# A change to a kernel

A Trainium2 kernel in raw Bass. Each change is traced through the code before it is run; then its result is given, and at the end why.

## The inputs

From the reference program:

~~~python
D_MODEL = 1024
BATCH = 1
SEQ = 256
DEPTH = 2
F32 = jnp.float32
N_EVEN = (DEPTH + 1) // 2
N_ODD = DEPTH // 2
EPS = 1e-6
ROPE_THETA = 500000.0
HG_DIM = 128
HG_WIDTH = D_MODEL // 2
HG_HEADS = HG_WIDTH // HG_DIM
HG_CHUNK = 64
NSA_HD = 64
NSA_WIDTH = D_MODEL // 2
NSA_HEADS = NSA_WIDTH // NSA_HD
NSA_KV = 2
CMP_LEN = 32
CMP_STRIDE = 16
CMP_HIDDEN = 256
SEL_LEN = 64
SEL_TOPN = 8
NSA_WINDOW = 512
NSA_QBLOCK = 64
FORCE_BONUS = 1e4
SWA_HD = 64
SWA_HEADS = D_MODEL // SWA_HD
SWA_KV = 2
SWA_WINDOW = 128
SWA_QBLOCK = 128
N_GROUPS = 4
EXP_PER_GROUP = 8
N_EXPERTS = N_GROUPS * EXP_PER_GROUP
TOP_K = 2
EXPERT_FF = 512
MOE_BLOCK = 256
EV_PROJ = 4 * HG_WIDTH + NSA_WIDTH + 6 * NSA_KV * NSA_HD + 3 * NSA_HEADS
OD_PROJ = SWA_HEADS * SWA_HD + 2 * SWA_KV * SWA_HD
kernel_name = 'hybrid_hgrn2_nsa_swa_hmoe'
~~~

The reference program's inputs, by name, type and shape:

~~~text
x: float32 [1, 256, 1024]
ev_norm: float32 [1, 1024]
ev_w_in: float32 [1, 1024, 3352]
hg_lb_logits: float32 [2, 512]
hg_out_gain: float32 [1, 128]
nsa_q_gain: float32 [1, 64]
nsa_k_gain: float32 [1, 3, 64]
nsa_cmp_pe: float32 [1, 2, 32, 64]
nsa_cmp_w1: float32 [1, 2, 2048, 256]
nsa_cmp_w2: float32 [1, 2, 256, 64]
ev_w_out: float32 [1, 1024, 1024]
od_norm: float32 [1, 1024]
od_w_in: float32 [1, 1024, 1280]
swa_q_gain: float32 [1, 64]
swa_k_gain: float32 [1, 64]
swa_sinks: float32 [1, 16]
od_w_out: float32 [1, 1024, 1024]
moe_norm: float32 [2, 1024]
moe_w_grp: float32 [2, 1024, 4]
moe_b_grp: float32 [2, 4]
moe_w_exp: float32 [2, 1024, 32]
moe_b_exp: float32 [2, 32]
moe_w_gate: float32 [2, 32, 1024, 512]
moe_w_up: float32 [2, 32, 1024, 512]
moe_w_down: float32 [2, 32, 512, 1024]
~~~

## The kernel

This version passes the check below. Parts that the changes do not touch are left out, as marked.

~~~python
from contextlib import ExitStack
import numpy as np
import concourse.bass as bass
from concourse import mybir
P = 128
S = 256
TT = S // P
D = 1024
KD = D // P
EPS = 1e-6
HG_H, HG_D = 4, 128
HGW = HG_H * HG_D
HD = 64
NH, NG = 8, 2
CMP_LEN, CMP_STRIDE, CMP_HID = 32, 16, 256
NCMP = S // CMP_STRIDE - CMP_LEN // CMP_STRIDE + 1
# ... lines 17 to 19 left out
CAP = 32
QE = 4
# ... lines 22 to 39 left out
NEG = -1.0e30
# ... lines 41 to 49 left out
    at, out = 0, {}
# ... lines 51 to 64 left out
def build(nc, weights, small, table, x_in, xT_in, out):
    F, I32, U32 = mybir.dt.float32, mybir.dt.int32, mybir.dt.uint32
    ALU, ACT, AX = mybir.AluOpType, mybir.ActivationFunctionType, mybir.AxisListType
    ctx = ExitStack()
    with ctx:
        def sb(name, shape, dt=F):
            return ctx.enter_context(nc.sbuf_tensor(name, shape, dt))
        def sem(name):
            return ctx.enter_context(nc.semaphore(name))
# ... lines 74 to 78 left out
        probT = sb("probT", [P, 2, 1024])
# ... lines 80 to 87 left out
        hT = side[2][:, 0:2048].rearrange("p (k t) -> p k t", k=KD)
        prob = side[2][:, 2048:4096].rearrange("p (b c) -> p b c", b=2)
        at = 0
        def piece(shape, names, **sizes):
            nonlocal at
            n = int(np.prod(shape))
# ... lines 94 to 100 stand in the diff
        kcT = piece([2, 2, 16], "g j n", g=2, j=2)
        assert at <= CW
        scr = sb("scr", [P, TT * 12 * HD])
        gate = sb("gate", [P, TT, NH, 3])
# ... lines 105 to 109 left out
        PS = ctx.enter_context(nc.psum_tensor("PS", [P, 8, 512], F))
        cat = xn
# ... lines 112 to 117 left out
        decay = prob[:, 0, :]
        mixed = prob[:, 1, :]
        hv = cat[:, :, 0:HGW]
        hgate = hk[:, :, :].rearrange("p h t -> p (h t)").rearrange("p (a n) -> p a n", a=TT)
# ... lines 122 to 128 stand in the diff
        hidden_parts = scr[:, 1280:1536]
        squares = xn[:, 1, 512:1024]
        qT_free = qT[:, NH // 2:, :].rearrange("p a t -> p (a t)")
        vbd = qT_free[:, 0:512].rearrange("p (g h d) -> p g h d", g=2, h=4)
        pcT = qT_free[:, 512:1024].rearrange("p (g a t) -> p g a t", g=2, a=TT)
        flat = heads[:, :, :, :].rearrange("p a h d -> p (a h d)")
        kcd = flat[0:16, 768:1024].rearrange("p (g r d) -> p g r d", g=2, r=2)
        pc = flat[:, 1024:1280].rearrange("p (a h n) -> p a h n", a=TT, h=NH)
# ... lines 137 to 149 left out
        def tb(name, parts=P):
            return TB[0:parts, TABLE[name][0]:TABLE[name][1]]
        ident = tb("id")
        ST, _ = columns([("ssq", 2), ("var", 2), ("rs", 2), ("nt", 8), ("eps", 1), ("lbm", 4), ("lbe", 8),
# ... lines 154 to 158 left out
        def s(name, parts=P):
            return st[0:parts, ST[name][0]:ST[name][1]]
# ... lines 161 to 168 left out
        chunk_done = sem("chunk_done")
        zeroed = sem("zeroed")
# ... lines 171 to 177 left out
        hq_ready, gates_read = sem("hq_ready"), sem("gates_read")
# ... lines 179 to 181 left out
        hv_ready, hgate_ready, hgate_gained = sem("hv_ready"), sem("hgate_ready"), sem("hgate_gained")
# ... lines 183 to 185 left out
        head_sq, head_ssq, head_rs, heads_ready = (sem("head_sq"), sem("head_ssq"), sem("head_rs"),
# ... lines 187 to 189 left out
        blocks_ready, cmp_parts, cmp_hid, cmp_gelu = (sem("blocks_ready"), sem("cmp_parts"), sem("cmp_hid"),
                                                      sem("cmp_gelu"))
# ... lines 192 to 204 stand in the diff
        m_pick, m_pickw_turned, m_pickT = sem("m_pick"), sem("m_pickw_turned"), sem("m_pickT")
        m_gathered, m_gatherT = sem("m_gathered"), sem("m_gatherT")
# ... lines 207 to 213 left out
        units = even_units + odd_units
        U1 = len(even_units)
# ... lines 216 to 221 left out
        G1 = len(even_groups)
        def key_slot(u, h):
            layer, b = units[u][0:2]
            return 2 * b + h // 4 if layer == 0 else h // 8
        def width(u):
            return P if units[u][2] == 0 else S
# ... lines 228 to 235 stand in the diff
            def first_piece(h):
                a, b = h * CW // HG_H, (h + 1) * CW // HG_H
# ... lines 238 to 309 left out
        def _(pool):
            pool.memset(s("eps"), EPS).then_inc(zeroed, 1)
            pool.wait_ge(zeroed, 1)
            pool.memset(scT[:, :, :, :], 0.0).then_inc(zeroed, 1)
            pool.wait_ge(zeroed, 2)
            pool.memset(lrest, 0.0).then_inc(zeroed, 1)
            pool.wait_ge(zeroed, 3)
            pool.memset(kT_lo[64:P, :, :], 0.0).then_inc(zeroed, 1)
# ... lines 318 to 333 stand in the diff
                m = 1 << (lv - 1)
                a = lsum.rearrange("p h (n b m) -> p (h n) b m", b=2, m=m)
                r = lrest.rearrange("p h (n b m) -> p (h n) b m", b=2, m=m)
                nb = HG_H * S // (2 * m)
                pool.wait_ge(decay_ready, lv)
                pool.tensor_tensor(r[:, :, 0, :], r[:, :, 0, :], a[:, :, 1, m - 1:m].broadcast_to([P, nb, m]),
                                   ALU.add).then_inc(pool_step, 1)
                n += 1
                pool.wait_ge(pool_step, n)
                pool.tensor_tensor(a[:, :, 1, :], a[:, :, 1, :], a[:, :, 0, m - 1:m].broadcast_to([P, nb, m]),
                                   ALU.add).then_inc(sums_ready, 1)
                pool.wait_ge(sums_ready, lv)
            for t in range(TT):
                pool.wait_ge(hgate_ready, t + 1)
                pool.tensor_tensor(hgate[:, t, :].rearrange("p (h d) -> p h d", h=HG_H),
                                   hgate[:, t, :].rearrange("p (h d) -> p h d", h=HG_H),
                                   sm("hgg").unsqueeze(1).broadcast_to([P, HG_H, HG_D]),
# ... lines 351 to 360 stand in the diff
                pe.wait_ge(w_landed[even_slot(c)], 16 * (c // NRING + 1))
# ... lines 362 to 384 left out
            def project(w, bank, t, n, ks=range(KD)):
                for k in ks:
                    mm = pe.matmul(PS[:, bank, 0:n], hT[:, k, t * P:(t + 1) * P], w[:, k, 0:n],
                                   start=(k == 0), stop=(k == KD - 1))
                return mm
# ... lines 390 to 420 left out
            def scores(u):
                if u >= 1:
                    pe.wait_ge(masked, u)
                _, _, t, h0, n = units[u]
                for j in range(n):
                    h = h0 + j
                    kT = kT_hi if h % 2 else kT_lo
                    mm = pe.matmul(scores_at(u, j), qT[:, h // 2, t * P:(t + 1) * P],
# ... lines 429 to 435 stand in the diff
                    mm = pe.transpose(PS[:, 2 + c // 4, (c % 4) * P:(c % 4 + 1) * P],
# ... lines 437 to 453 stand in the diff
                pe.wait_ge(heads_ready, q + 1)
                for p_ in range(4):
                    mm = pe.transpose(PS[:, bank, p_ * P:(p_ + 1) * P],
                                      heads[:, t, lo + 2 * p_:lo + 2 * p_ + 2, :].rearrange("p a d -> p (a d)"), ident)
                mm.then_inc(q_turned, 1)
            def turn_keys(layer):
                ks, kb = (4, 2) if layer == 0 else (2, 0)
                pe.wait_ge(heads_ready, TT if layer == 0 else G1 + TT)
                for k in range(ks):
                    for t in range(TT):
                        mm = pe.transpose(PS[:, kb + k // 2, (k % 2) * S + t * P:(k % 2) * S + (t + 1) * P],
                                          kdup[:, t, k, :, :].rearrange("p a d -> p (a d)"), ident)
                mm.then_inc(k_turned, 1)
            def keys_read(layer):
# ... lines 468 to 486 stand in the diff
                return project(w, groups[q][4], groups[q][0], n)
            def project_first():
                w = ring[:, 0, :].rearrange("p (h k n) -> p h k n", h=HG_H, k=KD)
# ... lines 490 to 595 left out
            pe.wait_ge(hv_ready, 2)
# ... lines 597 to 623 stand in the diff
                    o = PS[:, 6 + t, h * P:(h + 1) * P]
                    if t == 1:
# ... lines 626 to 647 stand in the diff
                for k in range(KD):
                    mm = pe.matmul(PS[:, 7 if n else 5, 0:256], hT[:, k, P:2 * P], w[:, k, at:at + 256],
                                   start=(k == 0), stop=(k == KD - 1))
                mm.then_inc(chunk_done if n else quarter_done, 1)
            def turn_last(u, n):
                pe.wait_ge(x_ready, 5 * (u // 2) + 4 + n)
                for k in (4 + 2 * n, 5 + 2 * n):
                    tr = pe.transpose(PS[:, 0 if n else 3, (k % 2) * P:(k % 2 + 1) * P],
                                      x[:, 1, k * P:(k + 1) * P], ident)
                tr.then_inc(last_turned if n else hT_turned, 1)
# ... lines 658 to 751 left out
            end0 = experts(0, 0)
# ... lines 753 to 759 left out
            heads_of(w, G1, 256).then_inc(heads_projected, 1)
            heads_of(w, G1 + 1, 256).then_inc(chunk_done, 1)
            wq0 = cols(odd_landed(1, end0))
            heads_of(wq0, G1 + 2, 512).then_inc(heads_projected, 1)
            wq1 = cols(odd_landed(2, end0))
# ... lines 765 to 805 stand in the diff
        def _(act):
            steps = [0]
            def link(ins):
                steps[0] += 1
                ins.then_inc(act_step, 1)
                act.wait_ge(act_step, steps[0])
            def banks(b, n):
                return PS[:, b:b + n, :].rearrange("p b c -> p (b c)")
            def rsqrt(dst, src, done, scale=1.0, bias=0.0):
                link(act.activation(dst, src, ACT.Ln, bias=bias, scale=scale))
                act.activation(dst, dst, ACT.Exp, scale=-0.5).then_inc(done, 1)
# ... lines 817 to 901 left out
            def evacuate_queries(n, q, bank):
                act.wait_ge(q_turned, n)
                t, lo = groups[q][0:2]
                act.activation(qT[:, lo // 2:lo // 2 + 4, t * P:(t + 1) * P],
                               PS[:, bank, :].rearrange("p (a t) -> p a t", a=4), ACT.Copy).then_inc(q_read, 1)
            def evacuate_keys(layer):
                ks, kb = (4, 2) if layer == 0 else (2, 0)
                act.wait_ge(k_turned, layer + 1)
                act.activation(kT_hi[64:P, 0:ks, :].rearrange("p a t -> p (a t)"),
                               PS[64:P, kb:kb + ks // 2, :].rearrange("p b c -> p (b c)"),
                               ACT.Copy).then_inc(kT_act, 1)
            def exps(u):
                act.wait_ge(shifted, u + 1)
                n, b = units[u][4], u % 2
                w = width(u)
                if units[u][0] == 1:
                    es = s("es")[:, 8 * (u % 4):8 * (u % 4) + n]
# ... lines 919 to 936 stand in the diff
            take_heads(1, chunk_done, 3)
            head_rsqrt(1)
            decays(3)
            act.wait_ge(chunk_done, 4)
            act.activation(hidden_parts, PS[:, 5, 0:S], ACT.Copy).then_inc(gate_parts_ready, 1)
            decays(4)
            act.wait_ge(gates_done, 1)
            act.activation(gate[:, :, :, :].rearrange("p a h b -> p a (h b)"),
                           PS[:, 5, S:S + 64].rearrange("p (a n) -> p a n", a=TT)[:, :, 0:24],
                           ACT.Exp, scale=-1.0).then_inc(gates_read, 1)
# ... lines 947 to 952 left out
            act.preload_act_table(ACT.Gelu_apprx_tanh)
# ... lines 954 to 960 stand in the diff
                for g in range(2):
                    pre = hidden[:, 1, half, g, :].unsqueeze(1).broadcast_to([P, 4, NCMP])
                    ins = act.activation(hcv[:, half, g, :, 0:NCMP], pre, ACT.Gelu_apprx_tanh)
            ins.then_inc(cmp_gelu, 1)
# ... lines 965 to 967 left out
            act.activation(hv[:, 0, :], PS[:, 4, :], ACT.Copy).then_inc(hv_ready, 1)
# ... lines 969 to 974 left out
            act.wait_ge(chunk_done, 8)
            act.activation(hv[:, 1, :], PS[:, 4, :], ACT.Copy).then_inc(hv_ready, 1)
            exps(0)
            act.wait_ge(cmp_shift, 1)
# ... lines 979 to 1011 stand in the diff
                act.wait_ge(x_ready, 5 * layer + 4)
                act.activation(prob[:, 1, 0:768], x[:, 1, 0:768], ACT.Square, accum_out=s("ssqa")).then_inc(ssq_part, 1)
                act.wait_ge(x_ready, 5 * layer + 5)
                act.activation(prob[:, 1, 768:D], x[:, 1, 768:D], ACT.Square,
                               accum_out=s("ssq")[:, 1:2]).then_inc(ssq_ready, 1)
# ... lines 1017 to 1020 left out
                act.activation(xn[:, 1, :], x[:, 1, :], ACT.Copy, scale=s("rs")[:, 1:2]).then_inc(xn_ready, 1)
                act.wait_ge(grp_shift, layer + 1)
                act.activation(s("ge"), s("ge"), ACT.Exp).then_inc(grp_exp, 1)
# ... lines 1024 to 1059 left out
            take_heads(G1 + 2, heads_projected, 4)
            head_rsqrt(G1 + 2)
            take_heads(G1 + 3, heads_projected, 5)
# ... lines 1063 to 1085 stand in the diff
            router(1)
            experts(1, end0)
        @block.vector
        def _(dve):
            steps = [0]
            def link(ins):
                steps[0] += 1
                ins.then_inc(dve_step, 1)
                dve.wait_ge(dve_step, steps[0])
            def tt(o, a, b, op):
                return dve.tensor_tensor(o, a, b, op)
            def last(ap, n):
                return ap.unsqueeze(len(ap.shape)).broadcast_to(list(ap.shape) + [n])
            def mid(ap, n):
                return ap.unsqueeze(1).broadcast_to([ap.shape[0], n, ap.shape[1]])
            def banks(b, n):
                return PS[:, b:b + n, :].rearrange("p b c -> p (b c)")
# ... lines 1103 to 1189 left out
            def head_sums(q):
                n = groups[q][2] - groups[q][1]
                c = 8 * (q % 4)
                dve.wait_ge(head_sq, q + 1)
                link(dve.tensor_reduce(s("hs")[:, c:c + n], squares[:, 0:n * HD].rearrange("p (h d) -> p h d", h=n),
                                       AX.X, ALU.add))
                mean(s("hs")[:, c:c + n], HD, head_ssq)
            def normalise_heads(q):
                t, lo, hi, gains, _ = groups[q]
                n = hi - lo
                dve.wait_ge(head_rs, q + 1)
                h = heads[:, t, lo:hi, :]
                c = 8 * (q % 4)
                refine(s("hr")[:, c:c + n], s("hs")[:, c:c + n], s("nt")[:, 0:n])
                link(tt(h, h, last(s("hr")[:, c:c + n], HD), ALU.mult))
                for a, b, g in gains:
                    ins = tt(heads[:, t, a:b, :], heads[:, t, a:b, :], mid(sm(g), b - a), ALU.mult)
                link(ins)
                tmp = [rots[:, j * 64:j * 64 + n * 8].rearrange("p (h c) -> p h c", h=n) for j in range(4)]
                ins = rope(h, h, mid(tb("cos")[:, t * 8:(t + 1) * 8], n), mid(tb("sin")[:, t * 8:(t + 1) * 8], n),
                           tmp[0:2], tmp[2:4])
                if n < 8:
                    link(ins)
                    for r in range(2):
                        ins = dve.tensor_copy(kdup[:, t, 0:n, r, :], h)
                ins.then_inc(heads_ready, 1)
            def evacuate_keys(layer):
                ks, kb = (4, 2) if layer == 0 else (2, 0)
                dve.wait_ge(k_turned, layer + 1)
                dve.tensor_copy(kT_lo[0:64, 0:ks, :].rearrange("p a t -> p (a t)"),
                                PS[0:64, kb:kb + ks // 2, :].rearrange("p b c -> p (b c)")).then_inc(kT_dve, 1)
# ... lines 1221 to 1223 left out
            normalise_heads(0)
            mix(2)
            take(1)
# ... lines 1227 to 1233 stand in the diff
                    raw = PS[:, 4, (2 * kv + g) * P:(2 * kv + g + 1) * P]
                    half = CMP_STRIDE // 2
                    for hi in range(2):
                        src = raw[:, hi * half:hi * half + NCMP * half].rearrange("p (n l) -> p l n", l=half)
                        ins = tt(blocks[:, kv, hi * half:(hi + 1) * half, g, 0:NCMP], src,
                                 last(pe_[:, kv, hi * half:(hi + 1) * half], NCMP), ALU.add)
            ins.then_inc(blocks_ready, 1)
# ... lines 1241 to 1258 left out
            link(dve.tensor_reduce(s("gs", 16)[:, 0:2], kc_sq, AX.X, ALU.add))
# ... lines 1260 to 1268 left out
            for r in range(2):
                ins = dve.tensor_copy(kcd[:, :, r, :], kcn[:, :, :])
            ins.then_inc(kc_ready, 1)
            evacuate_keys(0)
# ... lines 1273 to 1279 stand in the diff
            def front(u):
                layer, _, t, h0, n = units[u]
                w = width(u)
                b = u % 2
                dve.wait_ge(scored, u + 1)
                if u >= 2:
                    dve.wait_ge(prob_turned, u - 1)
                pr = prob[:, b, :].rearrange("p (h c) -> p h c", h=n)
                mask = tb("causal" if layer == 0 else "window")
                mask = mask[:, P:2 * P] if t == 0 else mask
                rm = s("rmax")[:, 8 * b:8 * b + n]
                sc = banks(0, 2).rearrange("p (h c) -> p h c", h=n)
                for h in range(n):
                    ins = dve.tensor_tensor_reduce(pr[:, h, :], sc[:, h, :], mask, 1.0, 3.0 * NEG, ALU.add, ALU.max,
                                                   rm[:, h:h + 1])
                ins.then_inc(masked, 1)
                dve.wait_ge(masked, u + 1)
                if layer == 1:
                    sk = s("sink8")[:, h0:h0 + n]
# ... lines 1299 to 1325 stand in the diff
            for t in range(TT):
                scores = PS[:, 5, 256 + t * 128:256 + (t + 1) * 128].rearrange("p (h n) -> p h n", h=NH)
                ins = tt(pc[:, t, :, :], scores, mid(tb("cadd")[:, t * 16:(t + 1) * 16], NH), ALU.add)
            link(ins)
# ... lines 1330 to 1379 stand in the diff
                else:
                    n = first_chunk + 1
                    dve.wait_ge(chunk_done, n if iters is None else iters * QC + n)
                xs = x[:, t, half * 512:(half + 1) * 512]
                tt(xs, xs, PS[:, (4 if t else 6) + half, :], ALU.add).then_inc(x_ready, 1)
            def add_quarter(layer, n, first_chunk, iters):
                if n == 0:
                    dve.wait_ge(quarter_done, layer + 1)
                else:
                    c = first_chunk + 2
                    dve.wait_ge(chunk_done, c if iters is None else iters * QC + c)
                xs = x[:, 1, 512 + 256 * n:768 + 256 * n]
                tt(xs, xs, PS[:, 7 if n else 5, 0:256], ALU.add).then_inc(x_ready, 1)
            def evacuate_last(layer, n):
# ... lines 1394 to 1397 left out
                ks = slice(4 + 2 * n, 6 + 2 * n)
# ... lines 1399 to 1410 stand in the diff
                iota = tb("iota").unsqueeze(1).unsqueeze(1).broadcast_to([P, TT, QE, CAP])
                tt(pk, last(rk, CAP), iota, ALU.is_equal).then_inc(m_onehot, 1)
                dve.wait_ge(m_onehot, n)
            def weigh_picks(q, n):
                rk = rank[:, :, bass.ds(QE * q, QE)]
                pk = pick[:, :, :].rearrange("p a (e c) -> p a e c", e=QE)
                tt(pickw[:, :, :].rearrange("p a (e c) -> p a e c", e=QE), pk,
                   last(wexp[:, :, bass.ds(QE * q, QE)], CAP), ALU.mult).then_inc(m_pick, 1)
                dve.tensor_scalar(rk, rk, float(-CAP), None, ALU.add).then_inc(m_lowered, 1)
# ... lines 1420 to 1423 left out
            def choose(layer, t):
# ... lines 1425 to 1441 left out
                link(dve.max_index(at, top, lm))
                link(dve.tensor_scalar(idx, at[:, 0:2], -1.0, 64.0, ALU.mult, ALU.add))
                link(dve.tensor_scalar(o1, rev, idx[:, 0:1], None, ALU.is_equal))
# ... lines 1445 to 1451 stand in the diff
                evacuate_hT(u, 0)
# ... lines 1453 to 1455 left out
                dve.tensor_scalar(s("vara"), s("ssqa"), 1.0 / D, EPS, ALU.mult, ALU.add).then_inc(var_part, 1)
# ... lines 1457 to 1537 left out
            end0 = experts(0, 0)
# ... lines 1539 to 1543 left out
            for q in range(G1, G1 + 3):
# ... lines 1545 to 1572 stand in the diff
    n = w.shape[1]
    w = np.pad(w, ((0, 0), (0, -n % 512)))
    return w.reshape(KD, P, -1, 512).transpose(2, 1, 0, 3).reshape(-1, P, CW)
# ... lines 1576 to 1619 left out
    hgq, hgf, hgi, hgg, nq, kc, vc, ks, vs, kw, vw, gt = [w[:, cut[n]:cut[n + 1]] for n in range(12)]
# ... lines 1621 to 1635 left out
    for layer, base in ((0, MOE0), (1, MOE1)):
# ... lines 1637 to 1654 left out
    for layer in range(2):
# ... lines 1656 to 1669 left out
~~~

## The check

Each version is built for the chip and then run in the instruction-level simulator with its race detector on. The run must end, and the outputs must be finite and agree with the reference within bounds. A version can fail by a data race, a semaphore race, a deadlock, NaN or inf, wrong values, a read of memory that it has not written, or a refusal by the build. The simulator fills memory that was never written with NaN and refuses most reads of bytes that still belong to an earlier tile.

## Change 1, to the kernel above

~~~diff
--- before.py
+++ after.py
@@ -94,7 +94,7 @@
             at += n
             return side[3][:, at - n:at].rearrange("p (%s) -> p %s" % (names, names), **sizes)
         heads = piece([TT, SW_H + SW_G, HD], "a h d", a=TT, h=SW_H + SW_G)
-        v1 = piece([TT, 4, HD + 1], "a k d", a=TT, k=4)
+        v1 = piece([TT, 4, HD], "a k d", a=TT, k=4)
         pc32 = piece([TT, NH, 32], "a h n", a=TT, h=NH)
         hcv = piece([2, 2, 4, 32], "h g r n", h=2, g=2, r=4)
         hck = piece([2, 2, 16], "h g n", h=2, g=2)
@@ -122,7 +122,6 @@
         og = scr[:, 0:1024]
         osq = heads[:, :, :, :].rearrange("p a h d -> p (a h d)")[:, 0:TT * HGW]
         bflat = blocks[:, :, :, :, :].rearrange("p a b c d -> p (a b c d)")
-        weighted = scr[:, 1024:1024 + 8 * HD].rearrange("p (b h c) -> p b h c", b=2, h=4)
         sc01 = bflat[:, 0:HG_H * P].rearrange("p (h t) -> p h t", h=HG_H)
         rots = scr[:, 1024:1280]
         kcn = scr[0:16, 1408:1536].rearrange("p (g d) -> p g d", g=2)
@@ -192,13 +191,13 @@
         cmp_kv, kc_ssq, kc_rs, kc_ready = sem("cmp_kv"), sem("kc_ssq"), sem("kc_rs"), sem("kc_ready")
         kc_turned, kcT_ready, cmp_scored = sem("kc_turned"), sem("kcT_ready"), sem("cmp_scored")
         cmp_shift, cmp_exp, pc_ready, pc_turned = sem("cmp_shift"), sem("cmp_exp"), sem("pc_ready"), sem("pc_turned")
-        pcT_ready, cmp_pv, cmp_out = sem("pcT_ready"), sem("cmp_pv"), sem("cmp_out")
+        pcT_ready, cmp_masked = sem("pcT_ready"), sem("cmp_masked")
         scored, masked, shifted, exped = sem("scored"), sem("masked"), sem("shifted"), sem("exped")
-        prob_turned, probT_ready, pv_done, o_done = (sem("prob_turned"), sem("probT_ready"), sem("pv_done"),
-                                                     sem("o_done"))
+        scaled, prob_turned, probT_ready = sem("scaled"), sem("prob_turned"), sem("probT_ready")
+        pv_done, oT_ready = sem("pv_done"), sem("oT_ready")
         hg_o, hg_sq, hg_ssq, hg_rs, cat_ready = (sem("hg_o"), sem("hg_sq"), sem("hg_ssq"), sem("hg_rs"),
                                                  sem("cat_ready"))
-        cat_turned, catT_ready, out_done = sem("cat_turned"), sem("catT_ready"), sem("out_done")
+        cat_turned, catT_ready, out_done = sem("cat_turned"), [sem(f"catT_ready{t}") for t in range(TT)], sem("out_done")
         routed, grp_shift, grp_exp, e2_shift, e2_exp = (sem("routed"), sem("grp_shift"), sem("grp_exp"),
                                                         sem("e2_shift"), sem("e2_exp"))
         chosen, ranked, route_ready = sem("chosen"), sem("ranked"), sem("route_ready")
@@ -228,8 +227,10 @@
         def scores_at(u, j):
             w = width(u)
             return PS[:, j * w // 512, j * w % 512:j * w % 512 + w]
-        def out_bank(u, j):
-            return 4 + j // 4 if units[u][2] == 0 else 4 + u % 2
+        def out_bank(u):
+            return 4 + (units[u][2] if units[u][0] == 0 else u % 2)
+        def out_chunks(u):
+            return units[u][3] // 2, (units[u][3] + units[u][4]) // 2
         block = ctx.enter_context(nc.Block())
         @block.sync
         def _(sp):
@@ -318,16 +319,14 @@
             pool.wait_ge(zeroed, 4)
             pool.memset(kT_hi[0:64, :, :], 0.0).then_inc(zeroed, 1)
             pool.wait_ge(zeroed, 5)
-            pool.memset(v1[:, :, :, HD:HD + 1], 1.0).then_inc(zeroed, 1)
+            pool.memset(hck[:, :, :, :], 0.0).then_inc(zeroed, 1)
             pool.wait_ge(zeroed, 6)
-            pool.memset(hck[:, :, :, :], 0.0).then_inc(zeroed, 1)
+            pool.memset(hcv[:, :, :, :, :], 0.0).then_inc(zeroed, 1)
             pool.wait_ge(zeroed, 7)
-            pool.memset(hcv[:, :, :, :, :], 0.0).then_inc(zeroed, 1)
+            pool.memset(kcT[:, :, :, :], 0.0).then_inc(zeroed, 1)
             pool.wait_ge(zeroed, 8)
-            pool.memset(kcT[:, :, :, :], 0.0).then_inc(zeroed, 1)
+            pool.memset(pc32[:, :, :, :], 0.0).then_inc(zeroed, 1)
             pool.wait_ge(zeroed, 9)
-            pool.memset(pc32[:, :, :, :], 0.0).then_inc(zeroed, 1)
-            pool.wait_ge(zeroed, 10)
             pool.memset(blocks[:, :, :, :, :], 0.0).then_inc(zeroed, 1)
             n = 0
             for lv in range(1, LEVELS - 1):
@@ -351,10 +350,8 @@
                                    ALU.mult).then_inc(hgate_gained, 1)
             pool.wait_ge(hT_turned, 2 * TT + 1)
             pool.memset(kT_lo[64:P, :, :], 0.0).then_inc(zeroed, 1)
-            pool.wait_ge(zeroed, 12)
+            pool.wait_ge(zeroed, 11)
             pool.memset(kT_hi[0:64, :, :], 0.0).then_inc(zeroed, 1)
-            pool.wait_ge(zeroed, 13)
-            pool.memset(v1[:, :, :, HD:HD + 1], 1.0).then_inc(zeroed, 1)
         @block.tensor
         def _(pe):
             def landed(c):
@@ -429,7 +426,7 @@
                                    kT[:, key_slot(u, h), 0:width(u)], start=True, stop=True)
                 mm.then_inc(scored, 1)
             def turn_probs(u):
-                pe.wait_ge(exped, u + 1)
+                pe.wait_ge(scaled, u + 1)
                 if u >= 1:
                     pe.wait_ge(probT_ready, u)
                 for c in range(8):
@@ -437,17 +434,19 @@
                                       prob[:, u % 2, c * P:(c + 1) * P], ident)
                 mm.then_inc(prob_turned, 1)
             def values(u):
-                _, _, t, h0, n = units[u]
+                layer, _, t, h0, n = units[u]
                 pe.wait_ge(probT_ready, u + 1)
-                before = u - 1 if units[u][2] == 1 and u >= 1 and units[u - 1][2] == 1 else u
-                if before >= 1:
-                    pe.wait_ge(o_done, before)
-                for j in range(n):
-                    o = PS[:, out_bank(u, j), (j % 4) * (HD + 1):(j % 4 + 1) * (HD + 1)]
+                if layer == 1 and u >= U1 + 2:
+                    pe.wait_ge(oT_ready, 3 + u - U1 - 1)
+                pT = probT[:, u % 2, :].rearrange("p (j a c) -> p j a c", j=n, a=t + 1)
+                run = 4 if layer == 0 else n
+                for j in range(0, n, run):
+                    at = ((h0 + j) // 2 if layer == 0 else j // 2) * P
                     for a in range(t + 1):
-                        c = j * (t + 1) + a
-                        mm = pe.matmul(o, probT[:, u % 2, c * P:(c + 1) * P], v1[:, a, key_slot(u, h0 + j), :],
-                                       start=(a == 0), stop=(a == t))
+                        for half in range(2):
+                            mm = pe.matmul(PS[half * HD:(half + 1) * HD, out_bank(u), at:at + run // 2 * P],
+                                           v1[:, a, key_slot(u, h0 + j), :], pT[:, j + half:j + run:2, a, :],
+                                           start=(layer == 1 and a == 0), stop=(a == t), skip_group_check=True)
                 mm.then_inc(pv_done, 1)
             def turn_queries(q, bank):
                 t, lo = groups[q][0:2]
@@ -468,19 +467,30 @@
                 pe.wait_ge(kT_dve, layer + 1)
                 pe.wait_ge(kT_act, layer + 1)
                 if layer == 1:
-                    pe.wait_ge(zeroed, 14)
-            def turn_cat(layer, t):
-                pe.wait_ge(cat_ready, TT * layer + t + 1)
-                b = 0 if t else 6
-                for k in range(KD):
-                    tr = pe.transpose(PS[:, b + k // 4, (k % 4) * P:(k % 4 + 1) * P],
-                                      cat[:, t, k * P:(k + 1) * P], ident)
-                tr.then_inc(cat_turned, 1)
+                    pe.wait_ge(zeroed, 12)
+            def turn_cat():
+                pe.wait_ge(cat_ready, 1)
+                for t in range(TT):
+                    for k in range(HG_H):
+                        tr = pe.transpose(PS[:, 6 + t, k * P:(k + 1) * P], cat[:, t, k * P:(k + 1) * P], ident)
+                    tr.then_inc(cat_turned, 1)
+            def catT_complete(layer, t, k):
+                if layer == 0:
+                    if k == 0:
+                        pe.wait_ge(catT_ready[t], 1)
+                    elif k == 4:
+                        pe.wait_ge(oT_ready, 2 if t else 1)
+                    elif k == 6 and t:
+                        pe.wait_ge(oT_ready, 3)
+                elif k % (2 if t else 4) == 0:
+                    pe.wait_ge(oT_ready, 3 + (3 + k // 2 if t else 1 + k // 4))
             def out_projection(layer, t, half, c, iters, ks=range(KD)):
                 w = cols(landed(c + half) if layer == 0 else odd_landed(c + half, iters))
-                if half == 0:
-                    pe.wait_ge(catT_ready, 2 * (TT * layer + t + 1))
-                mm = project(w, (4 if t else 6) + half, t, 512, ks)
+                if layer == 0 and half == 1:
+                    pe.wait_ge(catT_ready[1], 1)
+                for k in ks:
+                    catT_complete(layer, t, k)
+                    mm = project(w, (4 if t else 6) + half, t, 512, [k])
                 if KD - 1 in ks:
                     mm.then_inc(chunk_done if t else out_done, 1)
             def heads_of(w, q, n):
@@ -597,27 +607,6 @@
             project(w, 4, 0, 512).then_inc(hgate_done, 1)
             level(8)
             scores(1)
-            project(w, 7, 1, 512).then_inc(chunk_done, 1)
-            turn_probs(0)
-            pe.wait_ge(pc_ready, 1)
-            for g in range(2):
-                for t in range(TT):
-                    mm = pe.transpose(PS[:, 5, (g * TT + t) * P:(g * TT + t + 1) * P],
-                                      pc32[:, t, 4 * g:4 * g + 4, :].rearrange("p h n -> p (h n)"), ident)
-            mm.then_inc(pc_turned, 1)
-            scores(2)
-            pe.wait_ge(pcT_ready, 1)
-            pe.wait_ge(hgate_ready, 1)
-            for t in range(TT):
-                for g in range(2):
-                    mm = pe.matmul(PS[:, 4 + t, g * 256:(g + 1) * 256], pcT[:, g, t, :],
-                                   vbd[:, g, :, :].rearrange("p h d -> p (h d)"), start=True, stop=True)
-            mm.then_inc(cmp_pv, 1)
-            turn_probs(1)
-            scores(3)
-            pe.wait_ge(cmp_out, 1)
-            values(0)
-            pe.wait_ge(hgate_ready, 2)
             pe.wait_ge(lvl_read, LEVELS)
             for t in range(TT):
                 for h in range(HG_H):
@@ -626,22 +615,41 @@
                         pe.matmul(o, sc01[:, h, :], hv[:, 0, h * P:(h + 1) * P], start=True, stop=False)
                     mm = pe.matmul(o, scT[:, h, t, :], hv[:, t, h * P:(h + 1) * P], start=(t == 0), stop=True)
             mm.then_inc(hg_o, 1)
+            project(w, 3, 1, 512).then_inc(chunk_done, 1)
+            pe.wait_ge(pc_ready, 1)
+            for g in range(2):
+                for t in range(TT):
+                    mm = pe.transpose(PS[:, 5, (g * TT + t) * P:(g * TT + t + 1) * P],
+                                      pc32[:, t, 4 * g:4 * g + 4, :].rearrange("p h n -> p (h n)"), ident)
+            mm.then_inc(pc_turned, 1)
+            scores(2)
+            pe.wait_ge(hgate_ready, 2)
+            turn_probs(0)
+            pe.wait_ge(pcT_ready, 1)
+            for t in range(TT):
+                for g in range(2):
+                    for c in range(2):
+                        pe.matmul(PS[:, 4 + t, (2 * g + c) * P:(2 * g + c + 1) * P],
+                                  vbd[:, g, 2 * c:2 * c + 2, :].rearrange("p h d -> p (h d)"), pcT[:, g, t, :],
+                                  start=(g == 0 and c == 0), stop=False, skip_group_check=True)
+            turn_probs(1)
+            scores(3)
+            values(0)
             values(1)
+            turn_cat()
             turn_probs(2)
             scores(4)
             values(2)
             turn_probs(3)
             scores(5)
-            turn_cat(0, 0)
             values(3)
+            out_projection(0, 0, 0, 9, None)
             turn_probs(4)
-            out_projection(0, 0, 0, 9, None)
+            out_projection(0, 0, 1, 9, None, range(KD // 2))
+            values(4)
             turn_probs(5)
-            values(4)
+            out_projection(0, 0, 1, 9, None, range(KD // 2, KD))
             values(5)
-            out_projection(0, 0, 1, 9, None, range(KD // 2))
-            turn_cat(0, 1)
-            out_projection(0, 0, 1, 9, None, range(KD // 2, KD))
             def out_quarter(layer, n, c, iters):
                 w = cols(landed(c + 1) if layer == 0 else odd_landed(c + 1, iters))
                 at = 512 - 256 * (2 - n)
@@ -765,41 +773,41 @@
             heads_of(wq1, G1 + 3, 512).then_inc(heads_projected, 1)
             turn_keys(1)
             turn_queries(G1 + 2, 1)
-            pe.wait_ge(head_sq, G1 + 1)
-            heads_of(wq0, G1 + 4, 512).then_inc(chunk_done, 1)
             pe.wait_ge(q_read, 3)
             keys_read(1)
             scores(U1)
+            pe.wait_ge(head_sq, G1 + 1)
+            heads_of(wq0, G1 + 4, 512).then_inc(chunk_done, 1)
             turn_queries(G1 + 3, 2)
-            pe.wait_ge(head_sq, G1 + 2)
-            heads_of(wq1, G1 + 5, 512).then_inc(chunk_done, 1)
             pe.wait_ge(q_read, 4)
             scores(U1 + 1)
             turn_probs(U1)
+            pe.wait_ge(head_sq, G1 + 2)
+            heads_of(wq1, G1 + 5, 512).then_inc(chunk_done, 1)
             turn_queries(G1 + 4, 6)
             values(U1)
             pe.wait_ge(q_read, 5)
             scores(U1 + 2)
             turn_probs(U1 + 1)
+            scores(U1 + 3)
             values(U1 + 1)
+            out_projection(1, 0, 0, 3, end0, range(KD // 2))
             turn_queries(G1 + 5, 7)
-            scores(U1 + 3)
             turn_probs(U1 + 2)
             pe.wait_ge(q_read, 6)
             scores(U1 + 4)
+            out_projection(1, 0, 0, 3, end0, range(KD // 2, KD))
+            turn_probs(U1 + 3)
             values(U1 + 2)
-            turn_cat(1, 0)
-            turn_probs(U1 + 3)
             scores(U1 + 5)
             values(U1 + 3)
+            out_projection(1, 0, 1, 3, end0, range(KD // 2))
             turn_probs(U1 + 4)
-            out_projection(1, 0, 0, 3, end0)
+            out_projection(1, 0, 1, 3, end0, (4, 5))
+            values(U1 + 4)
             turn_probs(U1 + 5)
-            values(U1 + 4)
+            out_projection(1, 0, 1, 3, end0, (6, 7))
             values(U1 + 5)
-            out_projection(1, 0, 1, 3, end0, range(KD // 2))
-            turn_cat(1, 1)
-            out_projection(1, 0, 1, 3, end0, range(KD // 2, KD))
             router(1, 3, end0)
             experts(1, end0)
         @block.scalar
@@ -919,18 +927,21 @@
                     act.activation(es, es, ACT.Exp, scale=HD ** -0.5)
                 for j in range(n):
                     pr = prob[:, b, j * w:(j + 1) * w]
-                    ins = act.activation(pr, pr, ACT.Exp, bias=s("nm")[:, 8 * b + j:8 * b + j + 1], scale=HD ** -0.5)
+                    c = 8 * b + j
+                    if n == 8:
+                        ins = act.activation(pr, pr, ACT.Exp, bias=s("nm")[:, c:c + 1], scale=HD ** -0.5)
+                    else:
+                        ins = act.activation(pr, pr, ACT.Exp, bias=s("nm")[:, c:c + 1], scale=HD ** -0.5,
+                                             accum_out=s("rc")[:, c:c + 1])
                 ins.then_inc(exped, 1)
             def evacuate_probs(u):
                 act.wait_ge(prob_turned, u + 1)
                 act.activation(probT[:, u % 2, :], banks(2, 2), ACT.Copy).then_inc(probT_ready, 1)
-            def evacuate_cat(layer, t):
-                act.wait_ge(cat_turned, TT * layer + t + 1)
-                act.activation(hT[:, 4:8, t * P:(t + 1) * P],
-                               PS[:, 1 if t else 7, :].rearrange("p (k t) -> p k t", k=4),
-                               ACT.Copy).then_inc(catT_ready, 1)
+            def evacuate_cat():
+                act.wait_ge(cat_turned, 2)
+                act.activation(hT[:, 0:4, P:2 * P], PS[:, 7, :].rearrange("p (k t) -> p k t", k=4),
+                               ACT.Copy).then_inc(catT_ready[1], 1)
             decays(1)
-            act.wait_ge(zeroed, 6)
             take_heads(0, heads_projected, 1)
             head_rsqrt(0)
             decays(2)
@@ -954,7 +965,7 @@
             act.wait_ge(chunk_done, 7)
             act.activation(hidden_parts, PS[:, 5, 0:CMP_HID], ACT.Copy).then_inc(cmp_parts, 1)
             act.wait_ge(cmp_hid, 1)
-            act.wait_ge(zeroed, 8)
+            act.wait_ge(zeroed, 7)
             hidden = PS[:, 5, 0:128].rearrange("p (h k g n) -> p k h g n", k=2, h=2, g=2)[:, :, :, :, 0:NCMP]
             for half in range(2):
                 act.activation(hck[:, half, :, 0:NCMP], hidden[:, 0, half, :, :], ACT.Gelu_apprx_tanh)
@@ -979,33 +990,32 @@
             pcf = pc[:, :, :, :].rearrange("p a h n -> p (a h n)")
             act.activation(pcf, pcf, ACT.Exp, scale=HD ** -0.5).then_inc(cmp_exp, 1)
             exps(1)
+            act.wait_ge(hg_o, 1)
+            act.activation(osq, banks(6, 2), ACT.Square).then_inc(hg_sq, 1)
+            act.wait_ge(hg_ssq, 1)
+            rsqrt(s("gr"), s("gs"), hg_rs)
             act.preload_act_table(ACT.Silu)
             act.wait_ge(hgate_done, 1)
             act.activation(hgate[:, 0, :], PS[:, 4, :], ACT.Silu).then_inc(hgate_ready, 1)
             act.wait_ge(chunk_done, 9)
-            act.activation(hgate[:, 1, :], PS[:, 7, :], ACT.Silu).then_inc(hgate_ready, 1)
+            act.activation(hgate[:, 1, :], PS[:, 3, :], ACT.Silu).then_inc(hgate_ready, 1)
             act.preload_act_table_set(LN_EXP)
-            evacuate_probs(0)
             act.wait_ge(pc_turned, 1)
             act.activation(pcT[:, :, :, :].rearrange("p g a t -> p (g a t)"), PS[:, 5, :],
                            ACT.Copy).then_inc(pcT_ready, 1)
+            evacuate_probs(0)
+            exps(2)
             evacuate_probs(1)
-            exps(2)
             exps(3)
-            act.wait_ge(hg_o, 1)
-            act.activation(osq, banks(6, 2), ACT.Square).then_inc(hg_sq, 1)
+            evacuate_cat()
             evacuate_probs(2)
-            act.wait_ge(hg_ssq, 1)
-            rsqrt(s("gr"), s("gs"), hg_rs)
+            evacuate_probs(3)
             exps(4)
-            evacuate_probs(3)
-            evacuate_cat(0, 0)
             exps(5)
             evacuate_probs(4)
             evacuate_probs(5)
             def router(layer):
                 u = 2 * layer + 1
-                evacuate_cat(layer, 1)
                 norm(u, 0)
                 evacuate_hT(u, 0)
                 evacuate_hT(u, 1)
@@ -1063,23 +1073,22 @@
             evacuate_keys(1)
             evacuate_queries(3, G1 + 2, 1)
             head_rsqrt(G1 + 3)
+            exps(U1)
             take_heads(G1 + 4, chunk_done, took + 2)
+            evacuate_queries(4, G1 + 3, 2)
             head_rsqrt(G1 + 4)
-            evacuate_queries(4, G1 + 3, 2)
-            exps(U1)
+            evacuate_probs(U1)
+            exps(U1 + 1)
             take_heads(G1 + 5, chunk_done, took + 3)
-            evacuate_probs(U1)
             evacuate_queries(5, G1 + 4, 6)
-            exps(U1 + 1)
             head_rsqrt(G1 + 5)
             evacuate_probs(U1 + 1)
             exps(U1 + 2)
             evacuate_queries(6, G1 + 5, 7)
+            exps(U1 + 3)
             evacuate_probs(U1 + 2)
-            exps(U1 + 3)
+            evacuate_probs(U1 + 3)
             exps(U1 + 4)
-            evacuate_cat(1, 0)
-            evacuate_probs(U1 + 3)
             exps(U1 + 5)
             evacuate_probs(U1 + 4)
             evacuate_probs(U1 + 5)
@@ -1227,7 +1236,7 @@
             head_sums(1)
             normalise_heads(1)
             dve.wait_ge(raw_done, 1)
-            dve.wait_ge(zeroed, 11)
+            dve.wait_ge(zeroed, 10)
             pe_ = sm("pe").rearrange("p (k l) -> p k l", k=2)
             for kv in range(2):
                 for g in range(2):
@@ -1273,7 +1282,7 @@
             mix(8)
             take(7)
             dve.wait_ge(kc_turned, 1)
-            dve.wait_ge(zeroed, 9)
+            dve.wait_ge(zeroed, 8)
             dve.tensor_copy(kcT[0:64, :, 0, :], PS[0:64, 5, 0:32].rearrange("p (g n) -> p g n", g=2))
             dve.tensor_copy(kcT[64:P, :, 1, :],
                             PS[64:P, 5, 0:32].rearrange("p (g n) -> p g n", g=2)).then_inc(kcT_ready, 1)
@@ -1299,27 +1308,37 @@
                     link(tt(rm, rm, sk, ALU.max))
                     tt(s("es")[:, 8 * (u % 4):8 * (u % 4) + n], sk, rm, ALU.subtract)
                 dve.tensor_scalar(s("nm")[:, 8 * b:8 * b + n], rm, -HD ** -0.5, None, ALU.mult).then_inc(shifted, 1)
-            def finish(u):
+            def scale(u):
                 layer, br, t, h0, n = units[u]
                 b = u % 2
+                dve.wait_ge(exped, u + 1)
+                rc = s("rc")[:, 8 * b:8 * b + n]
+                pr = prob[:, b, :].rearrange("p (h c) -> p h c", h=n)
+                if n == 8:
+                    link(dve.tensor_reduce(rc, pr, AX.X, ALU.add))
+                if layer == 1:
+                    link(tt(rc, rc, s("es")[:, 8 * (u % 4):8 * (u % 4) + n], ALU.add))
+                link(dve.reciprocal(rc, rc))
+                if layer == 0:
+                    link(tt(rc, rc, gate[:, t, h0:h0 + n, br + 1], ALU.mult))
+                if n == 8:
+                    ins = tt(pr, pr, last(rc, width(u)), ALU.mult)
+                else:
+                    for h in range(n):
+                        ins = dve.tensor_scalar(pr[:, h, :], pr[:, h, :], rc[:, h:h + 1], None, ALU.mult)
+                ins.then_inc(scaled, 1)
+            def take_outputs(u, c0, c1):
+                t = units[u][2]
+                k0 = 4 if units[u][0] == 0 else 0
+                at = 0 if units[u][0] == 0 else c0
                 dve.wait_ge(pv_done, u + 1)
-                nb = n // 4
-                o = PS[:, out_bank(u, 0):out_bank(u, 0) + nb, 0:4 * (HD + 1)].rearrange("p b (h c) -> p b h c", h=4)
-                rc = s("rc")[:, 8 * b:8 * b + n]
-                rc2 = rc.rearrange("p (b h) -> p b h", b=nb)
-                if layer == 1:
-                    es = s("es")[:, 8 * (u % 4):8 * (u % 4) + n].rearrange("p (b h) -> p b h", b=nb)
-                    link(tt(rc2, o[:, :, :, HD], es, ALU.add))
-                    link(dve.reciprocal(rc, rc))
-                    dst = cat[:, t, h0 * HD:(h0 + n) * HD].rearrange("p (b h c) -> p b h c", b=nb, h=4)
-                    tt(dst, o[:, :, :, 0:HD], last(rc2, HD), ALU.mult).then_inc(o_done, 1)
-                else:
-                    link(dve.reciprocal(rc2, o[:, :, :, HD]))
-                    link(tt(rc, rc, gate[:, t, h0:h0 + n, br + 1], ALU.mult))
-                    tt(weighted[:, 0:nb, :, :], o[:, :, :, 0:HD], last(rc2, HD), ALU.mult).then_inc(o_done, 1)
-                    dve.wait_ge(o_done, u + 1)
-                    dst = cat[:, t, HGW + h0 * HD:HGW + (h0 + n) * HD]
-                    link(tt(dst, dst, weighted[:, 0:nb, :, :].rearrange("p b h c -> p (b h c)"), ALU.add))
+                dve.tensor_copy(hT[:, k0 + c0:k0 + c1, t * P:(t + 1) * P],
+                                PS[:, out_bank(u), (c0 - at) * P:(c1 - at) * P].rearrange(
+                                    "p (k t) -> p k t", k=c1 - c0)).then_inc(oT_ready, 1)
+            dve.wait_ge(gates_read, 1)
+            gatef = gate[:, :, :, :].rearrange("p a h b -> p (a h b)")
+            link(dve.tensor_scalar(gatef, gatef, 1.0, None, ALU.add))
+            link(dve.reciprocal(gatef, gatef))
             dve.wait_ge(mixed_ready, LEVELS - 1)
             front(0)
             dve.wait_ge(cmp_scored, 1)
@@ -1330,50 +1349,45 @@
             pch = pc[:, :, :, :].rearrange("p a h n -> p (a h) n")
             link(dve.tensor_reduce(s("cm"), pch, AX.X, ALU.max))
             tt(pch, pch, last(s("cm"), 16), ALU.subtract).then_inc(cmp_shift, 1)
+            scale(0)
+            dve.wait_ge(cmp_exp, 1)
+            dve.wait_ge(zeroed, 9)
+            pcs = pc32[:, :, :, 0:16].rearrange("p a h n -> p (a h) n")
+            for t in range(TT):
+                ins = tt(pc32[:, t, :, 0:16], pc[:, t, :, :], mid(tb("cmul")[:, t * 16:(t + 1) * 16], NH), ALU.mult)
+            ins.then_inc(cmp_masked, 1)
+            dve.wait_ge(cmp_masked, 1)
+            link(dve.tensor_reduce(s("cd"), pcs, AX.X, ALU.add))
+            link(dve.tensor_scalar(s("cd"), s("cd"), 1e-30, None, ALU.max))
+            link(dve.reciprocal(s("cd"), s("cd")))
+            link(tt(s("cd").rearrange("p (a h) -> p a h", a=TT), s("cd").rearrange("p (a h) -> p a h", a=TT),
+                    gate[:, :, :, 0], ALU.mult))
+            tt(pcs, pcs, last(s("cd"), 16), ALU.mult).then_inc(pc_ready, 1)
             take(8)
             front(1)
-            dve.wait_ge(cmp_exp, 1)
-            dve.wait_ge(zeroed, 10)
-            for t in range(TT):
-                ins = tt(pc32[:, t, :, 0:16], pc[:, t, :, :], mid(tb("cmul")[:, t * 16:(t + 1) * 16], NH), ALU.mult)
-            ins.then_inc(pc_ready, 1)
-            dve.wait_ge(pc_ready, 1)
-            link(dve.tensor_reduce(s("cd"), pc32[:, :, :, 0:16].rearrange("p a h n -> p (a h) n"), AX.X, ALU.add))
-            link(dve.tensor_scalar(s("cd"), s("cd"), 1e-30, None, ALU.max))
-            link(dve.reciprocal(s("cd"), s("cd")))
-            dve.wait_ge(gates_read, 1)
-            gatef = gate[:, :, :, :].rearrange("p a h b -> p (a h b)")
-            link(dve.tensor_scalar(gatef, gatef, 1.0, None, ALU.add))
-            link(dve.reciprocal(gatef, gatef))
-            link(tt(s("cd").rearrange("p (a h) -> p a h", a=TT), s("cd").rearrange("p (a h) -> p a h", a=TT),
-                    gate[:, :, :, 0], ALU.mult))
-            front(2)
-            dve.wait_ge(cmp_pv, 1)
-            for t in range(TT):
-                ins = tt(cat[:, t, HGW:D].rearrange("p (h d) -> p h d", h=NH),
-                         PS[:, 4 + t, :].rearrange("p (h d) -> p h d", h=NH), last(s("cd")[:, t * NH:(t + 1) * NH], HD),
-                         ALU.mult)
-            ins.then_inc(cmp_out, 1)
-            dve.wait_ge(cmp_out, 1)
-            finish(0)
-            front(3)
-            finish(1)
             dve.wait_ge(hg_sq, 1)
             link(dve.tensor_reduce(s("gs"), osq.rearrange("p (h d) -> p h d", d=HG_D), AX.X, ALU.add))
             mean(s("gs"), HG_D, hg_ssq)
-            front(4)
+            scale(1)
             dve.wait_ge(hg_rs, 1)
             refine(s("gr"), s("gs"), s("nt"))
             link(tt(og.rearrange("p (h d) -> p h d", d=HG_D), banks(6, 2).rearrange("p (h d) -> p h d", d=HG_D),
                     last(s("gr"), HG_D), ALU.mult))
+            front(2)
             dve.wait_ge(hgate_gained, 2)
             tt(cat[:, :, 0:HGW], og.rearrange("p (a n) -> p a n", a=TT), hgate, ALU.mult).then_inc(cat_ready, 1)
-            finish(2)
+            scale(2)
+            front(3)
+            dve.wait_ge(cat_turned, 1)
+            dve.tensor_copy(hT[:, 0:4, 0:P], PS[:, 6, :].rearrange("p (k t) -> p k t", k=4)).then_inc(catT_ready[0], 1)
+            take_outputs(1, 0, 4)
+            scale(3)
+            front(4)
+            take_outputs(3, 0, 2)
+            scale(4)
             front(5)
-            def evacuate_cat(layer, t):
-                dve.wait_ge(cat_turned, TT * layer + t + 1)
-                dve.tensor_copy(hT[:, 0:4, t * P:(t + 1) * P],
-                                PS[:, 0 if t else 6, :].rearrange("p (k t) -> p k t", k=4)).then_inc(catT_ready, 1)
+            scale(5)
+            take_outputs(5, 2, 4)
             def add_half(layer, t, half, first_chunk, iters):
                 if t == 0:
                     dve.wait_ge(out_done, 2 * layer + half + 1)
@@ -1399,12 +1413,6 @@
                 tt(hT1[:, ks, :], PS[:, 0 if n else 3, 0:2 * P].rearrange("p (k t) -> p k t", k=2),
                    last(sm("g%d" % (2 * layer + 1))[:, ks], P), ALU.mult
                    ).then_inc(last_hT if n else hT_halves[1], 1)
-            evacuate_cat(0, 0)
-            finish(3)
-            finish(4)
-            finish(5)
-            dve.wait_ge(o_done, U1)
-            dve.memset(s("rcp"), 0.0).then_inc(cat_ready, 1)
             def one_hots(q, n):
                 rk = rank[:, :, bass.ds(QE * q, QE)]
                 pk = pick[:, :, :].rearrange("p a (e c) -> p a e c", e=QE)
@@ -1445,7 +1453,6 @@
                 dve.scalar_tensor_tensor(m, rev, idx[:, 1:2], o1, ALU.is_equal, ALU.add).then_inc(chosen, 1)
             def router(layer, first_chunk, iters, build):
                 u = 2 * layer + 1
-                evacuate_cat(layer, 1)
                 for half in range(2):
                     add_half(layer, 0, half, first_chunk, iters)
                 norm(u, 0)
@@ -1545,28 +1552,30 @@
                 head_sums(q)
                 normalise_heads(q)
             evacuate_keys(1)
-            for q in range(G1 + 3, G1 + 5):
-                head_sums(q)
-                normalise_heads(q)
+            head_sums(G1 + 3)
+            normalise_heads(G1 + 3)
             front(U1)
+            scale(U1)
+            head_sums(G1 + 4)
             front(U1 + 1)
-            finish(U1)
+            normalise_heads(G1 + 4)
+            scale(U1 + 1)
+            take_outputs(U1, *out_chunks(U1))
             head_sums(G1 + 5)
+            front(U1 + 2)
             normalise_heads(G1 + 5)
-            front(U1 + 2)
-            finish(U1 + 1)
+            take_outputs(U1 + 1, *out_chunks(U1 + 1))
+            scale(U1 + 2)
             front(U1 + 3)
-            dve.wait_ge(o_done, U1 + 2)
-            dve.memset(s("rcp"), 0.0).then_inc(cat_ready, 1)
+            scale(U1 + 3)
             front(U1 + 4)
-            finish(U1 + 2)
-            evacuate_cat(1, 0)
+            take_outputs(U1 + 2, *out_chunks(U1 + 2))
+            scale(U1 + 4)
             front(U1 + 5)
-            finish(U1 + 3)
-            finish(U1 + 4)
-            finish(U1 + 5)
-            dve.wait_ge(o_done, U1 + 6)
-            dve.memset(s("rcp"), 0.0).then_inc(cat_ready, 1)
+            take_outputs(U1 + 3, *out_chunks(U1 + 3))
+            scale(U1 + 5)
+            take_outputs(U1 + 4, *out_chunks(U1 + 4))
+            take_outputs(U1 + 5, *out_chunks(U1 + 5))
             router(1, DONE_ODD + 3, end0, end0 + 2)
             experts(1, end0)
 def chunked(w):
~~~

### Trace

1. Hunks in order.
- `v1` loses its 65th column, so later `piece` offsets in side[3] shrink. `weighted` goes.
- Semaphores: `cmp_pv`, `cmp_out`, `o_done` go; `cmp_masked`, `scaled`, `oT_ready` and a two-entry `catT_ready` come.
- `out_bank(u)` is 4+t in layer 0 and 4+u%2 in layer 1. `out_chunks` is new.
- Pool: both `v1` ones memsets go and the `zeroed` constants are renumbered.
- PE: `values` writes transposed outputs, `turn_cat` covers only the HGRN half, `catT_complete` waits per chunk, and both schedules are reordered. The projection that raises `chunk_done` to 9 moves from bank 7 to bank 3.
- ACT: `accum_out` into `rc` for n=4, one `evacuate_cat`, a `zeroed` 6 wait removed, reordering.
- DVE: `finish` becomes `scale` plus `take_outputs`; gates are inverted earlier; `pc32` is normalised before its transpose.

2. Zero counts. Pool raises `zeroed` for eps 1, scT 2, lrest 3, kT_lo 4, kT_hi 5, hck 6, hcv 7, kcT 8, pc32 9, blocks 10, then kT_lo 11 and kT_hi 12. ACT waits 7 for hck/hcv; DVE waits 10, 8, 9 for blocks, kcT, pc32; `keys_read(1)` waits 12. All match.

3. Does the removed ACT `zeroed` 6 wait guard more than the ones column? In `keys_read(0)`, PE waits `kT_dve`, and DVE waited `zeroed` 10 before `evacuate_keys(0)`, so both kT memsets are covered. The writes of scT and sc01 are inside `take`, whose lines are left out. Pool raises `sums_ready` after all ten memsets; whether each early writer hangs on it is not printed. This remains a small risk.

4. `values` geometry, layer 0, u=0 (t=0, h0=0, n=8). This unit order is inferred from the `take_outputs` calls. run=4, j=0: at=0, and half 0 takes heads 0,2 into partitions 0-63, columns 0-255; half 1 takes heads 1,3 into 64-127. j=4: at=256, key slot 2b+1. For u=4 (t=1, h0=4), at=256 in bank 5. Head 2k sits in the low half of chunk k, as the row order of hT needs. Stationary is [128,64], moving [128,2,128], output 256 columns. Layer 1, n=8: moving 4×128=512 fp32, exactly one bank, and one key slot serves all of h0..h0+7.

5. Accumulation bits. The compressed product starts only at g=0,c=0 per bank, with 128 output rows. The Trainium skill's PSUM page says this clears the bits of the whole 2 KiB bank over the written quadrants, so the other three chunks overwrite and set bits. `values` in layer 0 has start False, so it adds. Nothing with start touches bank 4 or 5 between the compressed product and the takes. In layer 1 the two halves start in separate quadrants, so neither clears the other.

6. The arithmetic. Each partition of `prob` is a query, so multiplying by gate/sum before the transpose equals the old division after it. Layer 1 adds `es` before the reciprocal. Compressed: `cd` = gate[...,0]/sum multiplies pcs, with `link` between dependent steps. The gate was inverted before `front(0)`, after `gates_read`. Row sums for n=4 come from `accum_out`, for n=8 from the reduce; the first precede use through `exped`, the second through `link`.

7. Reuse of `rc`: exps(2) writes columns 0-3 last read by scale(0). exps(2) waits `shifted` 3; front(2) waits `prob_turned` 1, and turn_probs(0) waits `scaled` 1. Ordered.

8. Layer 0 progress. DVE: front(0), compressed shift, scale(0), pc_ready, take(8), front(1). PE: scores(1) needs masked 1, then `lvl_read` from take(8), which needs ACT exps(0) and cmp_exp, and PE's level(8) issued ahead. hg_o feeds Square; hg_ssq and hg_rs follow. PE wants hgate_ready 2; ACT reaches both Silus after hg_rs, with chunk_done 9 already issued ahead. front(2) needs scored 3 and prob_turned 1, and turn_probs(0) needs scaled 1. turn_cat waits cat_ready 1, produced after front(2). turn_probs(2) waits scaled 3; take_outputs(1) waits pv_done 2, already ahead. No cycle through u=5.

9. Does DVE read bank 5 columns 0-255 in `take_outputs(3, 0, 2)` while PE runs values(4) into columns 256-511 of bank 5? That would be a collision despite disjoint columns. PE issues turn_probs(4) before values(4), and it waits `scaled` 5. DVE issues scale(4) after take_outputs(3) in its strict FIFO, and values(4) also needs probT_ready 5, which follows that turn. So the read ends first.

10. Other banks. Bank 3: project after `lvl_read`, read by the second Silu; turn_probs(0) waits hgate_ready 2. Bank 4: the first Silu precedes the same wait. Bank 5: pc transposes are read by ACT before pcT_ready. Banks 6/7: og is linked before cat_ready; out_projection half 0 waits catT_ready[0], half 1 waits catT_ready[1], each being the reader of that bank. The t=1 projection waits oT_ready 2 and 3 at k=4 and 6, before any quarter in bank 5.

11. probT double buffering: evacuation of u+2 needs values(u) done. turn_probs(2) follows values(0) and values(1); turn(3) follows values(2); turn(4) follows values(3). In layer 1, turn(U1+3) follows values(U1+1), and turn(U1+5) follows values(U1+4). Held by PE order.

12. `osq` overwrites heads columns 0-1023 earlier than before. Query, key and kcd transposes all precede hg_o on PE, and pc begins at 1024. No overlap.

13. Layer 1 counts. oT_ready enters at 3. values(U1+2) waits 4, U1+3 waits 5, U1+5 waits 7: each the take of u-2 in the same bank. catT_complete: t=0 waits 4, 5; t=1 waits 6, 7, 8, 9. These match take order. take_outputs(U1) writes hT's t=0 columns after heads_of(G1+5), which PE issued before values(U1).

14. Layer 1 progress. scores(U1) → front → exps → scale; take_heads(G1+4) needs heads_of after scores(U1). scores(U1+1) waits q_read 4, evacuated before head_rsqrt(G1+4). normalise(G1+4) follows front(U1+1). values(U1) feeds take(U1), then head_sums(G1+5), front(U1+2), releasing scores(U1+3). The last trips, U1+4 and U1+5, resolve likewise.

15. take_heads(G1+5) now follows evacuate_probs(U1). Could values(U1) hit its unread bank? The `groups` banks are left out; the head_sq waits suggest G1+4 reuses G1's bank and G1+5 reuses G1+1's. values(U1) touches only bank 4, and values(U1+1) in bank 5 comes after take_heads(G1+5) via probT_ready. With banks 4 and 5 this is safe, but the assignment is not visible.

16. Weighing. No printed line yields a fault. Residual risks are the unseen group banks, the dropped `zeroed` 6 wait, and acceptance of the stepped moving operand. The riskiest new access is the half-bank read in take_outputs(3), closed by `pe.wait_ge(scaled, u + 1)` in turn_probs(4). The forecast is a pass.

Verdict before the run: it passes the check (chance of passing: 79 in 100).

### Result

The version failed with a data race.

~~~text
PsumBankConflict: PSUM bank conflict (core 0): PE WRITE(PS) and the earlier DVE READ(PS) both use PSUM bank 4, partitions 0-31, and nothing orders them: the earlier instruction is DVE instruction #741 and engine PE is only synchronized with DVE instructions through #740.
Prior Instruction I-4953 : DVE TensorCopy wait:S[pv_done]>=11 out=[dt.float32@side2_set+1152:[[4096, 128], [256, 2], [1, 128]]] in=[dt.float32@PS_set+2048:[[4096, 128], [1, 256]]]  update:S[oT_ready]++1
Current Instruction I-2458 :  PE Matmult wait:S[oT_ready]>=6 out=[dt.float32@PS_set+2048:[[4096, 128], [1, 512]]] in=[dt.float32@ring_set:[[28672, 128], [1, 512]], dt.float32@side2_set+128:[[4096, 128], [1, 128]]] start_tensor_calc=True stop_tensor_calc=False tile_size=(128, 128) tile_position=(0, 0) 
~~~

## Trying a fix

The earlier access is `take_outputs(U1 + 4, ...)`: `pv_done` 11 is unit 10, `out_bank` gives bank 4, and the copy raises `oT_ready` to 8. The PE write is `project` at k=0 of `out_projection(1, 1, 0, ...)`, whose bank `(4 if t else 6) + half` is also 4. `catT_complete(1, 1, 0)` waits only for 6, the take of unit U1+2 that fills chunks 0 and 1. The new per-chunk waits therefore guard the operand but not the output bank; in the old order `turn_cat(1, 1)` came after all `o_done`. A repair must hold the first write to bank 4 until count 8, and any half 1 write to bank 5 until 9. `out_projection` knows the half and so the bank; `catT_complete` does not. Layer 0 passes count 1 before reusing bank 4.

~~~diff
--- before.py
+++ after.py
@@ -489,4 +489,6 @@
                 if layer == 0 and half == 1:
                     pe.wait_ge(catT_ready[1], 1)
+                if layer == 1 and t == 1:
+                    pe.wait_ge(oT_ready, 8 + half)
                 for k in ks:
                     catT_complete(layer, t, k)
~~~

PE now reaches bank 4 only after the copy that raises `oT_ready` to 8, and k=6 still waits for 9 before a quarter uses bank 5. PE has issued `values(U1 + 5)` by then, so both takes can finish and no cycle appears. All increments come from DVE in order. The remaining risk is a later fault in the left-out router lines, or wrong values; layer 0 likely ran through the same router already. Chance of passing: 86 in 100.

The patched version passed the check.

The run confirms that the wait for 8 closes the only conflict reported and that no deadlock follows; the patched version was not run on a chip. It cures the fault and gives up running k=0 to 3 of half 0 before that copy; k=4 waited for 8 already. The waits for 6, 7 and 8 are then spare; the one for 9 at k=6 still counts. The `half` term was not tested alone, and the calls for t=1, the order of the quarters after them and the forecast's remark on the router rest on left-out lines.

## Why change 1 failed

A wait that proves an operand ready need not prove that the bank that the product is written to is free: that bank's last reader has to be ordered before the write too. Before the change one wait did both, `pe.wait_ge(catT_ready, 2 * (TT * layer + t + 1))`, behind a `cat_ready` that followed every `finish`.

A chip could be harmed if the two overlap in time: the Trainium skill's PSUM page makes a TensorE write beside a VectorE read of one bank and quadrant a `PSUM_COLLISION`, with wrong data. The start matmul may also overwrite outputs not yet copied.

The trace in hindsight. Step 13 stopped short. It listed "t=1 waits 6, 7, 8, 9" and closed with "These match take order", which tests only whether each hT chunk is ready to read. Setting `(4 if t else 6) + half` beside `out_bank(u)` for the last two units would have shown the reuse. Step 10 made this bank check for layer 0 alone, and so "No printed line yields a fault" in step 16 is false.

The trace also never listed what the removed `catT_ready` wait had held back besides hT: `turn_cat(1, 1)` stood behind `dve.wait_ge(o_done, U1 + 6)`, and so behind every read of banks 4 and 5.

Step 9 stands: values(4) already follows `scaled` 5, which DVE raises after `take_outputs(3, 0, 2)`, and the patched version passed with no wait added there.

To carry over. When one wait for a whole tile is split into per-chunk waits, check each first matmul twice: that its input chunk is ready, and that every earlier reader of its destination PSUM bank is ordered before it, by that wait or by another.
